# A change to a kernel

A Trainium2 kernel in Tile. Each change is traced through the code before it is run; then its result is given, and at the end why.

## The inputs

From the reference program:

~~~python
D_MODEL = 1024
BATCH = 1
SEQ = 512
DEPTH = 1
EPS = 1e-6
GLA_HEADS = 4
GLA_HDK = 48
GLA_HDV = 96
GLA_DK = GLA_HEADS * GLA_HDK
GLA_DV = GLA_HEADS * GLA_HDV
GLA_LR = 16
GLA_TAU = 16.0
GLA_CHUNK = 64
SB_HEADS = 6
SB_HD = 64
SB_W = SB_HEADS * SB_HD
SB_BLOCK = 128
POOL_WINDOWS = (2, 4, 8, 16)
POOL_GROUPS = 4
POOL_GC = 64
POOL_W = POOL_GROUPS * POOL_GC
POOL_MAX = 16
D_MIX = GLA_DV + SB_W + POOL_W
PROJ_SIZES = (GLA_DK, GLA_DK, GLA_DV, GLA_DV, GLA_LR, SB_W, SB_W, SB_W, POOL_W)
D_PROJ = GLA_DK * 2 + GLA_DV * 2 + GLA_LR + SB_W * 3 + POOL_W
MOE_GROUPS = 4
MOE_EPG = 8
N_EXPERTS = MOE_GROUPS * MOE_EPG
MOE_TOPK = 2
D_EXPERT = 256
PLE_DIM = 256
kernel_name = "hybrid_gla_stickbreak_pool_hmoe"
_drawn_inputs = setup_inputs
def setup_inputs(seed: int = 0) -> dict:
    key = jax.random.key(seed)
    ks = jax.random.split(key, 24)
    L, D = DEPTH, D_MODEL
    nrm = lambda k, shape, s: jax.random.normal(k, shape, jnp.float32) * s
    gain = lambda k, shape: 1.0 + 0.02 * jax.random.normal(k, shape, jnp.float32)
    return {
        "x": nrm(ks[0], (BATCH, SEQ, D), 1.0),
        "p": nrm(ks[1], (DEPTH, BATCH, SEQ, PLE_DIM), 1.0),
        "norm1_g": gain(ks[2], (L, D)),
        "w_in": nrm(ks[3], (L, D, D_PROJ), D ** -0.5),
        "gla_w_lr2": nrm(ks[4], (L, GLA_LR, GLA_DK), GLA_LR ** -0.5),
        "gla_b_lr": nrm(ks[5], (L, GLA_DK), 0.1),
        "gla_norm_g": gain(ks[6], (L, GLA_HDV)),
        "pool_w": nrm(ks[7], (L, POOL_GROUPS, POOL_GC, POOL_GC), POOL_GC ** -0.5),
        "pool_scale": gain(ks[8], (L, POOL_W)),
        "w_out": nrm(ks[9], (L, D_MIX, D), D_MIX ** -0.5),
        "norm2_g": gain(ks[10], (L, D)),
        "router_group_w": nrm(ks[11], (L, D, MOE_GROUPS), D ** -0.5),
        "router_group_b": nrm(ks[12], (L, MOE_GROUPS), 0.01),
        "router_exp_w": nrm(ks[13], (L, D, N_EXPERTS), D ** -0.5),
        "router_exp_b": nrm(ks[14], (L, N_EXPERTS), 0.01),
        "exp_w_gate": nrm(ks[15], (L, N_EXPERTS, D, D_EXPERT), D ** -0.5),
        "exp_w_up": nrm(ks[16], (L, N_EXPERTS, D, D_EXPERT), D ** -0.5),
        "exp_w_down": nrm(ks[17], (L, N_EXPERTS, D_EXPERT, D), D_EXPERT ** -0.5),
        "ple_norm_g": gain(ks[18], (L, D)),
        "ple_gate_w": nrm(ks[19], (L, D, D), D ** -0.5),
        "ple_gate_b": nrm(ks[20], (L, D), 0.01),
        "ple_proj_w": nrm(ks[21], (L, PLE_DIM, D), PLE_DIM ** -0.5),
        "final_norm_g": gain(ks[22], (D,)),
    }
def setup_inputs(seed=0):
    import zlib
    import numpy as np
    out = dict(_drawn_inputs(seed))
    spreads = {}
    factors = {'gla_norm_g': 14.157,
     'pool_scale': 11.63,
     'router_group_b': 8.0,
     'router_exp_b': 18.707,
     'ple_norm_g': 64.0,
     'ple_gate_b': 64.0,
     'final_norm_g': 8.01,
     'norm2_g': 4.388}
    for name, (base, spread) in spreads.items():
        noise = np.random.default_rng([zlib.crc32(name.encode()), seed]).standard_normal(out[name].shape)
        drawn = base * np.exp(spread * noise) if base else spread * noise
        out[name] = __import__('jax').numpy.asarray(drawn.astype(out[name].dtype))
    for name, factor in factors.items():
        out[name] = (out[name] * factor).astype(out[name].dtype)
    return out
~~~

## The kernel

This version passes the check below. Parts that the changes do not touch are left out, as marked.

~~~python
from contextlib import ExitStack, nullcontext
import concourse.bass as bass
import concourse.tile as tile
from concourse import mybir
from concourse._compat import with_exitstack
F32 = mybir.dt.float32
F32R = mybir.dt.float32r
BF = mybir.dt.bfloat16
I32 = mybir.dt.int32
U32 = mybir.dt.uint32
U8 = mybir.dt.uint8
AF = mybir.ActivationFunctionType
ALU = mybir.AluOpType
PSUM = bass.MemoryType.PSUM
P = 128
S = 512
D = 1024
NT = S // P
KC = D // P
EPS = 1e-6
NWP = 5
WO_EARLY = (4, 5, 6, 7)
WO_LATE = (3, 0, 1, 2)
W_IN = (384, 400, 384, 384, 256, 384, 384)
FILL = (8, 3, 0, 1, 0, 1, 0, 1, 0, 1, 1, 1, 4, 2, 2, 2, 9)
PLE = (5, 1, 1, 1, 1, 1, 2, 2, 2, 2, 2, 2, 2, 2, 2)
PLE_LAST = 4
AHEAD = 3
NR, NL = 4, 9
CLEAR = (7, 8, 9, 10)
CAP = 64
def bcast(ap, parts=P):
    return bass.AP(tensor=ap.tensor, offset=ap.offset, ap=[[0, parts]] + [list(a) for a in ap.ap])
class Banks:
    USES = {"pj": (0, 1, 2), "z": (3, 4, 5, 6), "po": (7,),
            "pe": (0, 1, 2), "gu": (0, 1), "dn": (2, 3), "sc": (4, 5), "s4": (4, 5, 2, 3), "pg": (0, 1, 2, 3),
            "xt": (6,), "ht": (7,), "dp": (2, 3), "z3": (4, 5, 6)}
    def __init__(self, pool):
        self.pool, self.n = pool, {}
    def __call__(self, name, use):
        i = self.n[use] = self.n.get(use, -1) + 1
        banks = self.USES[use]
        return self.pool.tile([P, 512], F32, name=name, tag=f"b{banks[i % len(banks)]}")
def rsqrt_cols(nc, pool, ms, n, tag, K):
    r = pool.tile([P, n], F32, name=tag, tag=tag, bufs=2)
    nc.gpsimd.tensor_tensor(r, ms, K["mhalf"][:, :n], ALU.pow)
    return r
def split(nc, h, l, src):
    nc.scalar.activation(h, src, AF.Copy)
    nc.vector.tensor_tensor(l, src, h.bitcast(F32), ALU.subtract)
def out_proj(nc, K, mixh, mixl, hf, t, ks):
    p = K["ps"]("po", "pj")
    n = 0
    ts_, hs = slice(t * P, (t + 1) * P), slice(hf * 512, hf * 512 + 512)
# ... lines 55 to 63 left out
def mixers(ctx, tc, A, K, dbg):
    nc = tc.nc
    V, SC, PE, G = nc.vector, nc.scalar, nc.tensor, nc.gpsimd
    ident, mix, ps = K["ident"], K["mix"], K["ps"]
    sv = mix.tile([P, NT, 512], F32, name="sv", tag="m0")[:, :, :384]
    chunk = {}
    for i, js in ((3, (2, 3)), (1, (4, 5)), (2, (6, 7))):
        m = mix.tile([P, len(js), 2, S], F32R, name="mx", tag=f"m{i}")
# ... lines 72 to 76 left out
    pp = pctx.enter_context(tc.tile_pool(name="proj", bufs=1, side="left"))
    gectx = ExitStack()
    ge = gectx.enter_context(tc.tile_pool(name="ge", bufs=1, side="right"))
    gqT = ge.tile([P, 2, S], F32, name="gqT")
    gkT = ge.tile([P, 2, S], F32, name="gkT")
    gv = ge.tile([P, NT, 384], F32, name="gv")
    gs = ge.tile([P, NT, 384], F32, name="gs")
    sp = ge.tile([P, NT, 256], F32, name="sp")
    ntri = ge.tile([P, P], F32R, name="ntri")
    nones = ge.tile([P, P], F32R, name="nones")
    cum = ge.tile([P, P], F32R, name="cum")
    mask = ge.tile([P, 64], F32, name="mask")
    wlr2 = ge.tile([P, 256], F32, name="wlr2")
    wpool = ge.tile([P, 2, P], F32, name="wpool")
    pcol = ge.tile([P, 5], F32, name="pcol")
    pcorr = ge.tile([P, 2, 16], F32, name="pcorr")
    gng = ge.tile([P, 384], F32, name="gng")
    sbctx = ExitStack()
    sb = sbctx.enter_context(tc.tile_pool(name="sb", bufs=1, side="right"))
    half = lambda name: sb.tile([P, 16 + S], F32, name=name, tag="half", bufs=4)
    sqk = {}
    skl = K["eu"].tile([P, 3, S], F32R, name="skl", tag="u7")
    en = [0]
    def e_tile():
        n, en[0] = en[0] % 6, en[0] + 1
        return (gs, gv)[n // 3].rearrange("p t n -> p (t n)")[:, 512 * (n % 3):512 * (n % 3) + 512]
    def pj():
        return ps("pj", "pj")
    def pz():
        return ps("z", "z")
    xh = [pp.tile([P, S], F32R, name=f"xh{i}") for i in range(KC)]
    xl = [pp.tile([P, S], F32R, name=f"xl{i}") for i in range(KC)]
    g1 = pp.tile([P, KC], F32, name="g1")
    nc.scalar.dma_start(g1, A["norm1_g"])
    wp = []
    zeros = K["eu"].tile([P, 2048], F32, name="zero", tag="u6")
    G.memset(zeros[:, 256:], 0.0)
    def load_w(upto):
        with tc.high_priority() if len(wp) > 3 else nullcontext():
            while len(wp) < min(upto, 28):
                j, k0 = len(wp) // 4, 2 * (len(wp) % 4)
                raw = pp.tile([P, 2, 400], F32, name="wraw", tag="wraw", bufs=3)[:, :, :W_IN[j]]
# ... lines 119 to 123 left out
                w = pp.tile([P, 2, 2, 400], F32R, name="wp", tag="wp", bufs=NWP)[:, :, :, :W_IN[j]]
                split(nc, w[:, 0], w[:, 1], raw)
                wp.append(w)
    def piece(j, k):
        load_w(4 * j + k // 2 + NWP)
        w = wp[4 * j + k // 2]
        return w[:, 0, k % 2], w[:, 1, k % 2]
    xr = []
    for k in range(KC):
        tag, n = ("half", 4) if k < 7 else ("a", 2)
        xr.append(e_tile() if k < 3 else sb.tile([P, S], F32, name="xr", tag=tag, bufs=n))
# ... lines 135 to 144 left out
    with tc.issue_after(ld.ins):
        nc.sync.dma_start(ident, A["ident"])
        tri = sb.tile([P, 1280], F32, name="tri", tag="tl", bufs=2)[:, :256]
# ... lines 148 to 154 left out
    onec = pp.tile([P, 1], F32, name="onec")
    V.memset(onec, 1.0)
    ms = pp.tile([P, NT], F32, name="ms")
    rs = pp.tile([P, NT], F32, name="rs")
    R = pp.tile([P, S], F32, name="R")
    def warm(n):
        V.memset(zeros[:, :256], 0.0)
        z = zeros.bitcast(BF)[:, :512]
        p = pj()
        for _ in range(n):
            PE.matmul(p, z[:, :P], z, start=True, stop=True)
    def rms_cols():
        pm = ps("pm", "po")
        for t in range(NT):
            PE.matmul(pm[:, t:t + 1], xr[0][:, t * P:(t + 1) * P], onec, start=True, stop=True)
        V.tensor_scalar(ms, pm[:, :NT], 1.0 / D, EPS, ALU.mult, ALU.add)
        G.tensor_tensor(rs, ms, K["mhalf"][:, :NT], ALU.pow)
    def rms_row():
        pr = ps("pr", "po")
        for t in range(NT):
            PE.transpose(pr[:, t * P:(t + 1) * P], rs[:, t:t + 1].to_broadcast([P, P]), ident)
        SC.activation(R, pr, AF.Copy)
    def proj_T(j, blocks, at={}):
        p = [pj() for _ in blocks]
        n = 0
# ... lines 180 to 186 left out
        def rest():
            for (_, out, scale), q in zip(blocks, p):
                if isinstance(out, list):
                    for i, o in enumerate(out):
                        V.tensor_tensor(o, q[64 * i:64 * i + 64], R[64 * i:64 * i + 64], ALU.mult)
                elif scale is None:
                    V.tensor_tensor(out, q, R, ALU.mult)
                else:
                    V.scalar_tensor_tensor(out, q, scale, R, ALU.mult, ALU.mult)
        return rest
    def proj_tok(j, out, at={}, lr=None):
        p = [pz() if j == 1 else pj() for _ in range(3)] + [ps("po", "po") if j == 6 else pz()]
        n = 0
# ... lines 200 to 211 left out
    def sb_head(h, out):
# ... lines 213 to 215 left out
        th = sb.tile([P, 1280], F32R, name="th", tag="th", bufs=2)
        tl = sb.tile([P, 1280], F32R, name="tl", tag="tl", bufs=2)
        a = out[i0] = sb.tile([P, 1280], F32, name="a", tag="a", bufs=2)
        below = None
        def parts(o, n, t):
            V.tensor_copy(th[:, o:o + n], t[:, :n])
            V.tensor_tensor(tl[:, o:o + n], t[:, :n], th[:, o:o + n].bitcast(F32), ALU.subtract)
# ... lines 223 to 277 left out
    def pool_mix(c, u):
        w = [sb.tile([P, 1280], F32, name="pw", tag=("a", "tl")[c], bufs=2)[:, :16 + S] for _ in range(2)]
# ... lines 280 to 296 left out
    def log_sigmoid(out, x, tmp):
        SC.activation(tmp, x, AF.Abs)
        SC.activation(tmp, tmp, AF.Exp, scale=-1.0)
        SC.activation(tmp, tmp, AF.Ln, bias=1.0)
        V.scalar_tensor_tensor(out, x, 0.0, tmp, ALU.min, ALU.subtract)
    def gate_decay():
        for t in range(NT):
            p = pz()[:, :256]
            r = slice(32 * t, 32 * t + 32)
            PE.matmul(p, lrT[r], wlr2[r], start=True, stop=True)
            log_sigmoid(sp[:, t], p, e_tile()[:, :256])
    def gate_silu(t):
        tmp, sig = (gl.tile([P, 384], F32, name=n, tag=n, bufs=2) for n in ("tmp", "sig"))
        log_sigmoid(sig, gs[:, t, :], tmp)
        SC.activation(sig, sig, AF.Exp)
        G.tensor_tensor(gs[:, t, :], gs[:, t, :], gng, ALU.mult)
        G.tensor_tensor(gs[:, t, :], gs[:, t, :], sig, ALU.mult)
    def qk(j, *which, at={}):
        src = [half("sq")[:, :S] for _ in which]
        out = proj_T(j, [(i, x, 0.125 if kind == "q" else None) for x, (i, kind, c) in zip(src, which)], at)
        def rest():
            out()
            for x, (i, kind, c) in zip(src, which):
                if c not in sqk:
                    sqk[c] = K["eu"].tile([P, 4, S], F32R, name="sqk", tag=f"u{4 + c}")
# ... lines 322 to 366 left out
    for k in WO_EARLY:
        w = K["wo"][k] = K["eu"].tile([P, 2, D], F32R, name="wo", tag=f"u{k}")
        for hf in range(2):
            raw = pp.tile([P, 2, 400], F32, name="wraw", tag="wraw", bufs=3).rearrange("p k n -> p (k n)")[:, :512]
# ... lines 371 to 375 left out
    hp = ctx.enter_context(tc.tile_pool(name="hp", bufs=1, side="left"))
    h1 = K["h1"] = [hp.tile([P, D], F32, name=f"h1_{t}") for t in range(NT)]
# ... lines 378 to 380 left out
    def fill(n):
        for _ in range(n):
            next(parts, None)
    gctx = ExitStack()
    gl = gctx.enter_context(tc.tile_pool(name="gl", bufs=1, side="right"))
    E1 = gl.tile([P, 2, S], F32, name="E1")
    spl, sph = (gl.tile([P, NT, 256], F32R, name="sp2", tag=tag) for tag in ("E2", "E3"))
    kot = sp
    spf = sp.rearrange("p t n -> p (t n)")
    att = [gl.tile([P, NT, 64], F32, name=f"att{h}") for h in range(4)]
    ST = mix.tile([P, 2, 7, 96], F32, name="ST", tag="m0")
    o = gv
    oms = gl.tile([P, NT, 4], F32, name="oms")
# ... lines 394 to 410 left out
    E2, E3 = (gl.tile([P, 2, S], F32, name=tag, tag=tag) for tag in ("E2", "E3"))
# ... lines 412 to 419 left out
    for c in range(2):
        for i in range(2):
            p = ps("pa", "z")
            r0 = 64 * i
            for t in range(NT):
                for par in range(2):
                    n = slice(t * P + 64 * par, t * P + 64 * par + 64)
                    PE.matmul(p[64 * par:64 * par + 64, t * 64:t * 64 + 64], E2[r0:r0 + 64, c, n], gqT[r0:r0 + 64, c, n],
                              start=True, stop=True)
            V.copy_predicated(att[2 * c + i], causal, p[:, :256].rearrange("p (t n) -> p t n", t=NT))
    for t in range(NT):
        p = pz()
        for c in range(2):
            PE.transpose(p[:, c * P:(c + 1) * P], E3[:, c, t * P:(t + 1) * P], ident)
        SC.activation(kot[:, t, :], p[:, :256], AF.Copy)
    fill(FILL[1])
# ... lines 436 to 441 left out
    for n in range(7):
        t, r = n // 2, slice(64 * (n % 2), 64 * (n % 2) + 64)
        p = ps("pkv", "z").rearrange("p (c n) -> p c n", c=2)
        for c in range(2):
            for i in range(2):
                PE.matmul(p[64 * i:64 * i + 64, c, :96], kot[r, t, c * P + 64 * i:c * P + 64 * i + 64],
                          gv[r, t, 192 * c + 96 * i:192 * c + 96 * i + 96], start=True, stop=True)
        for c in range(2):
            if n == 0:
                V.tensor_copy(ST[:, c, 0], p[:, c, :96])
            else:
                V.scalar_tensor_tensor(ST[:, c, n], ST[:, c, n - 1], E1[:, c, n * 64 + 63:n * 64 + 64], p[:, c, :96],
                                       ALU.mult, ALU.add)
        fill(FILL[2 + n])
    def heads(t):
        p = pz()
        for h in range(4):
            for par in range(2):
                r = slice(64 * par, 64 * par + 64)
                PE.matmul(p[r, 96 * h:96 * h + 96], att[h][r, t], gv[r, t, 96 * h:96 * h + 96],
                          start=(h == 0), stop=False, skip_group_check=True)
        for h in range(4):
            for par in range(2):
# ... lines 465 to 467 left out
                PE.matmul(p[64 * par:64 * par + 64, 96 * h:96 * h + 96], gq2[i][:, c, n * 64:n * 64 + 64], ST[:, c, n - 1],
                          start=False, stop=False, skip_group_check=True)
        SC.activation(o[:, t, :], p[:, :384], AF.Copy)
        for h in range(4):
            SC.activation(spf[:, (h % 2) * 96:(h % 2) * 96 + 96], p[:, 96 * h:96 * h + 96], AF.Square, accum_out=oms[:, t, h:h + 1])
        V.tensor_scalar(oms[:, t], oms[:, t], 1.0 / 96, EPS, ALU.mult, ALU.add)
        ors = rsqrt_cols(nc, gl, oms[:, t], 4, "ors", K)
        V.tensor_tensor(hv(o[:, t]), hv(o[:, t]), ors[:, :, None].to_broadcast([P, 4, 96]), ALU.mult)
        V.tensor_tensor(o[:, t], gs[:, t], o[:, t], ALU.mult)
    def finish(t):
        p = ps("pt", "z")
        for c in range(3):
            PE.transpose(p[:, c * P:(c + 1) * P], o[:, t, c * P:(c + 1) * P], ident)
        pv = p[:, :384].rearrange("p (c n) -> p c n", c=3)
        ts_ = slice(t * P, (t + 1) * P)
        SC.activation(m[:, :, 0, ts_], pv[:, :2], AF.Copy)
        SC.activation(mixh[2][:, ts_], pv[:, 2], AF.Copy)
        V.tensor_tensor(m[:, :, 1, ts_], pv[:, :2], m[:, :, 0, ts_].bitcast(F32), ALU.subtract)
        V.tensor_tensor(mixl[2][:, ts_], pv[:, 2], mixh[2][:, ts_].bitcast(F32), ALU.subtract)
# ... lines 487 to 489 left out
    m = mix.tile([P, 2, 2, S], F32R, name="mx", tag="m0")
# ... lines 491 to 503 left out
def body(tc, A, out, dbg=None, stage=9):
    nc = tc.nc
    G = nc.gpsimd
    with ExitStack() as ctx:
        K = {}
        per = ctx.enter_context(tc.tile_pool(name="per", bufs=1, side="left"))
        K["mix"] = ctx.enter_context(tc.tile_pool(name="mix", bufs=1, side="right"))
        K["ident"] = per.tile([P, P], F32, name="ident")
        K["mhalf"] = per.tile([P, 16], F32, name="mhalf")
        G.memset(K["mhalf"], -0.5)
        K["eu"] = ctx.enter_context(tc.tile_pool(name="eu", bufs=1, side="left"))
        K["ps"] = Banks(ctx.enter_context(tc.tile_pool(name="ps", bufs=1, space=PSUM)))
        nc.scalar.preload_act_table_set("natural_log_exp_and_others")
        K["dram"] = ctx.enter_context(tc.tile_pool(name="dram", bufs=1, space=bass.MemoryType.DRAM))
        K["yd"] = K["dram"].tile([2 * S, D], F32, name="yd")
# ... lines 519 to 521 left out
def ffn(ctx, tc, A, K, mixh, mixl, out, dbg, stage):
    nc = tc.nc
    V, SC, PE, G = nc.vector, nc.scalar, nc.tensor, nc.gpsimd
    AX = mybir.AxisListType.X
    ident, mix = K["ident"], K["mix"]
    dram, yd = K["dram"], K["yd"]
    ul = ctx.enter_context(tc.tile_pool(name="ul", bufs=1, side="left"))
    cw = ctx.enter_context(tc.tile_pool(name="cw", bufs=1, side="left"))
    mw = ctx.enter_context(tc.tile_pool(name="mw", bufs=1, side="left"))
    ur = ctx.enter_context(tc.tile_pool(name="ur", bufs=1, side="right"))
    h1 = K["h1"]
    ring = [(ul, f"u{i}") for i in range(3, NL)] + [(K["eu"], f"u{k}") for k in WO_EARLY]
    ring += [(ul, "u2")] + [(ur, f"u{i}") for i in range(NR)]
    raw_slots = ring[NL - 4], (ul, "u2")
    wo_slots = [(ul, "u0"), (ul, "u1"), (mix, "m1"), (mix, "m2")]
    ring += wo_slots[:2]
    slot_of = {}
    def unit(dt, shape, slot=None):
        slot = slot or ring.pop(0)
        u = slot[0].tile(shape, dt, name="unit", tag=slot[1])
        slot_of[id(u)] = slot, u
        return u
    def free(*us):
        ring.extend(slot_of[id(u)][0] for u in us)
    def big(n, dt=F32, shape=(P, D)):
        return mw.tile(list(shape), dt, name="big", tag=f"big{n}")
    def xt_half(hf, dt=F32):
        return mw.tile([P, 4, P], dt, name="xT", tag=f"xT{hf}")
    order = ExitStack()
    order.enter_context(tc.manual_schedule(engines={mybir.EngineType.SP}))
    g2c = cw.tile([P, KC], F32, name="g2c")
    rw = cw.tile([P, KC, 36], F32, name="rw", tag="rw")
    rb = mw.tile([P, 36], F32, name="rb")
    cm = cw.tile([P, 3, P], BF, name="cm")
    io = cw.tile([P, 104], F32, name="io")
    g3c = cw.tile([P, KC], F32, name="g3c")
    stri, ones, identb = cm[:, 0], cm[:, 1], cm[:, 2]
    iota32, iota64 = io[:, 0:32], io[:, 32:96]
    cmf = cw.tile([P, 448], F32, name="cmf", tag="cmf")[:, :384]
    ps = K["ps"]
    wo = K["wo"]
    def load_wo():
        raws = [unit(F32, [P, 2, D], slot) for slot in raw_slots]
        for i, k in enumerate(WO_LATE):
            raw = raws[i // 2][:, i % 2]
            nc.sync.dma_start(raw, A["w_out"][k])
            wo[k] = unit(F32R, [P, 2, D], wo_slots[i])
            SC.activation(wo[k][:, 0], raw, AF.Copy)
            (V if i >= 2 else G).tensor_tensor(wo[k][:, 1], raw, wo[k][:, 0].bitcast(F32), ALU.subtract)
    def part(hf, t, ks):
        for _ in out_proj(nc, K, mixh, mixl, hf, t, ks):
            pass
    slab, loads = {}, []
    def load_units(m=96):
        while ring and m and len(slab) < 96:
            n, m = len(slab), m - 1
            n = n - n % 6 + (0, 3, 1, 4, 2, 5)[n % 6]
            slab[n] = unit(F32, [P, 2048])
            loads.append(nc.sync.dma_start(slab[n], A["w_exp"][n // 3, n % 3]).ins)
            if len(loads) > AHEAD:
                tc.add_manual_dep(loads[-1], loads[-1 - AHEAD].name,
                                  mybir.DependencyInfo(mybir.DependencyClass.Sync, mybir.DependencyReason.DATA))
# ... lines 584 to 588 left out
    nc.sync.dma_start(io, A["iotas"])
    nc.sync.dma_start(g3c, A["ple_norm_c"])
    load_units(3)
    nc.sync.dma_start(rb, bcast(A["router_b"]))
    load_units(2)
    pl_in, eo, kept = [], [], []
    def ple_load():
        pl_in.extend((big(0), unit(F32, [P, 2, D])))
        nc.sync.dma_start(pl_in[0], A["pT"])
        nc.sync.dma_start(pl_in[1], A["ple_proj_w"])
    def ple_steps():
        pT, pW = pl_in
        for j in range(8):
            t, hf = j // 2, j % 2
            p = ps("pe", "sc" if j < 7 else "gu")
            for c in range(2):
                for k in range(2):
# ... lines 606 to 608 left out
                    if c == k == 1:
                        kept.append((t, hf, p))
                        ple_out()
                    yield
    def ple_out():
        while kept and kept[0][0] // 2 < len(eo):
            t, hf, p = kept.pop(0)
            SC.activation(eo[t // 2][:, t % 2, hf * 512:hf * 512 + 512], p, AF.Copy)
    ple_left = ple_steps()
    def ple(n):
        for _ in range(n):
            next(ple_left, None)
    V.tensor_copy(cm.rearrange("p a b -> p (a b)"), cmf)
    V.tensor_tensor(rw, rw, g2c[:, :, None].to_broadcast([P, KC, 36]), ALU.mult)
    tnd = dram.tile([S, D], F32, name="tnd")
    Ab = mw.tile([P, NT, 32], BF, name="Ab")
    pr_ = cw.tile([P, 448], F32, name="pr", tag="cmf")
    posA = pr_[:, :128].rearrange("p (t e) -> p t e", t=NT)
    Rt = pr_[:, 128:].bitcast(BF).rearrange("p (t i c) -> p t i c", t=NT, i=16)
    V.tensor_copy(Rt[:, :, :, 6:8], io[:, 96:104].rearrange("p (t o c) -> p t o c", t=NT, o=1).to_broadcast([P, NT, 16, 2]))
    gp = mw.tile([P, NT, 8], F32, name="gp")
    V.memset(gp, -3.0e38)
    def small(name, n, dt=F32, bufs=2):
        return mw.tile([P, n], dt, name=name, tag=name, bufs=bufs)
    def zt(name):
        return ps(name, "z")
    rt_in, rt_r = {}, {}
    def route_in(t, hf):
        if hf == 0:
            rt_in[t] = small("ms2", 2), {}, ps("pl", "po")
        ms2, hT, pl = rt_in[t]
        hs = slice(hf * 512, hf * 512 + 512)
        p = zt("xt")
        for k in range(4):
            PE.transpose(p[:, k * P:(k + 1) * P], h1[t][:, (4 * hf + k) * P:(4 * hf + k + 1) * P], ident)
        hT[hf] = xt_half(hf)
        SC.activation(hT[hf].rearrange("p k n -> p (k n)"), p, AF.Copy)
        junk = mw.tile([P, 512], BF, name="junk", tag="hidT")
        SC.activation(junk, h1[t][:, hs], AF.Square, accum_out=ms2[:, hf:hf + 1])
    def logits(t, hf):
        ms2, hT, pl = rt_in[t]
        for k in range(4 * hf, 4 * hf + 4):
            PE.matmul(pl[:, :36], hT[hf][:, k % 4], rw[:, k], start=(k == 0), stop=(k == KC - 1))
    def route(t):
# ... lines 653 to 655 left out
        r = rt_r[t] = rsqrt_cols(nc, mw, ms, 1, f"rs2{t}", K)
        tn = big(t % 2)
        SC.activation(tn, h1[t], AF.Copy, scale=r)
        nc.scalar.dma_start(tnd[t * P:(t + 1) * P, :], tn)
        yield
# ... lines 661 to 675 left out
        V.tensor_tensor(pr.rearrange("p (g e) -> p g e", g=4), lg.rearrange("p (g e) -> p g e", g=4),
                        oh[:, :, None].to_broadcast([P, 4, 8]), ALU.mult)
        yield
        V.tensor_reduce(ein, pr.rearrange("p (g e) -> p e g", g=4), AX, ALU.add)
# ... lines 680 to 693 left out
    def position(t):
        pp = ps("pp", "z3" if t > 1 else "z")
        for j in range(t):
            PE.matmul(pp[:, :32], ones, Ab[:, j], start=(j == 0), stop=False)
        PE.matmul(pp[:, :32], stri, Ab[:, t], start=(t == 0), stop=True)
        V.scalar_tensor_tensor(posA[:, t], Ab[:, t], -1024.0, pp[:, :32], ALU.mult, ALU.add)
    def weights(t, g8, e8, id2, c0):
# ... lines 701 to 715 left out
        V.scalar_tensor_tensor(cw, c0, wk[:, 0:1], c1, ALU.mult, ALU.add)
        rt = lambda i: Rt[:, t, :, 2 * i:2 * i + 2]
        pe = lambda a: a.rearrange("p (i e) -> p i e", e=2)
        V.tensor_copy(rt(0), pe(cw))
        V.tensor_tensor(pe(c0), pe(cw), rt(0), ALU.subtract)
# ... lines 721 to 724 left out
    def run(steps, n=99):
        for _ in range(n):
            if next(steps, 0) == 0:
                return False
        return True
    with tc.manual_schedule(engines={mybir.EngineType.PE}):
        for hf in range(2):
            part(hf, 0, WO_LATE[:2])
        for n in range(len(halves) - 1):
            part(halves[n][1], halves[n][0], WO_LATE[2:] if n < 2 else WO_LATE)
            if n >= 2:
                logits(*halves[n - 2])
# ... lines 737 to 749 left out
        with tc.manual_schedule(engines={mybir.EngineType.DVE}):
# ... lines 751 to 755 left out
            run(last_part)
        ring.extend(((mix, "m3"), (mix, "m1"), (mix, "m2")))
        for hf in range(2):
            route_in(NT - 1, hf)
        logits(NT - 1, 0)
    if dbg:
        for t in range(NT):
            dbg(f"h1{t}", h1[t])
        dbg("posA", posA.rearrange("p t e -> p (t e)"))
    if stage < 2:
        return
    Dm = {}
    SL = mw.tile([P, 4, 10], F32, name="SL")
    wsl = mw.tile([P, 16], F32, name="wsl")
    idx = mw.tile([P, 16], I32, name="idx")
    idy = mw.tile([P, 16], I32, name="idy")
    xg2 = mix.tile([P, 2, D], F32, name="xg", tag="m0")
# ... lines 773 to 775 left out
    def slot_sums(i, c0, c1):
        p = ps("sl", "ht")
        for t in range(NT):
            PE.matmul(p[:, c0:c1], Dm[i][:, t].rearrange("p e s -> p (e s)"), Rt[:, t, i, c0:c1], start=(t == 0), stop=(t == NT - 1))
        V.tensor_copy(SL[:, i % 4, c0:c1], p[:, c0:c1])
    def one_hot(i, t):
        if t == 0:
            Dm[i] = mw.tile([P, NT, 2, 64], BF, name="Dm", tag="Dm")
        V.tensor_tensor(Dm[i][:, t], iota64[:, None, :].to_broadcast([P, 2, 64]),
                        posA[:, t, 2 * i:2 * i + 2, None].to_broadcast([P, 2, 64]), ALU.is_equal)
    def fetch(i):
        slot_sums(i, 6 if i < 2 else 0, 8 if i < 2 else 10)
        V.scalar_tensor_tensor(idx[:, i:i + 1], SL[:, i % 4, 6:7], 1024.0, SL[:, i % 4, 7:8], ALU.add, ALU.add)
        G.indirect_dma_start(out=xg[i % 2], out_offset=None, in_=tnd,
                             in_offset=bass.IndirectOffsetOnAxis(ap=idx[:, i:i + 1], axis=0),
                             bounds_check=S - 1, oob_is_err=False)
    def slots_of(i):
        for t in range(NT):
            one_hot(i, t)
        fetch(i)
    def slot_weights(i):
        if i < 2:
            slot_sums(i, 0, 10)
        no = small("no", 1)
        V.tensor_tensor(no, SL[:, i % 4, 6:7], SL[:, i % 4, 7:8], ALU.add)
        for e in range(2):
            r = slice(64 * e, 64 * e + 64)
            V.tensor_reduce(wsl[r, i:i + 1], SL[r, i % 4, :6].rearrange("p (c e) -> p e c", e=2)[:, e], AX, ALU.add)
            V.scalar_tensor_tensor(idy[r, i:i + 1], SL[r, i % 4, 8 + e:9 + e], 1024.0, no[r], ALU.add, ALU.add)
    def hot_rms(t):
        for e in range(2):
            V.tensor_scalar(hot[:, t, 64 * e:64 * e + 64], iota64, posA[:, t, e:e + 1], rt_r[t], ALU.is_equal, ALU.mult)
    x0 = []
    def spread(t):
        if t == 0:
            x0.extend(ps("x0", "dp") for _ in range(2))
        for c in range(KC):
            PE.matmul(x0[c // 4][:, c % 4 * P:(c % 4 + 1) * P], h1[t][:, c * P:(c + 1) * P], hot[:, t],
                      start=(t == 0 and c % 4 == 0), stop=(t == NT - 1), skip_group_check=True)
    def gather_T(i, hf):
        xTs[i, hf] = xt_half(hf)
        if i == 0:
            p = x0[hf]
        else:
            p = ps("xt", "dn" if hf else "xt")
            for k in range(4):
                PE.transpose(p[:, k * P:(k + 1) * P], xg[i % 2][:, (4 * hf + k) * P:(4 * hf + k + 1) * P], ident)
        V.tensor_tensor(xTs[i, hf], p.rearrange("p (a b) -> p a b", a=4),
                        g2c[:, 4 * hf:4 * hf + 4, None].to_broadcast([P, 4, P]), ALU.mult)
    hid_, out_, DTs = {}, {}, {}
    def gate_up(i, between):
        w = [[slab[6 * i + 3 * e + j] for j in range(3)] for e in range(2)]
# ... lines 828 to 834 left out
        sg, hid = mw.tile([P, 256], F32, name="sg", tag="hidT"), cw.tile([P, 256], F32, name="hid", tag="rw")
# ... lines 836 to 839 left out
    def onehot_T(i):
        pD = ps("pD", "xt").bitcast(BF)[:, :512].rearrange("p (t n) -> p t n", t=NT)
        for t in range(NT):
            PE.transpose(pD[:, t], Dm[i][:, t].rearrange("p e s -> p (e s)"), identb)
        DTs[i] = xt_half(0, F32R)
        SC.activation(DTs[i], pD, AF.Copy)
    def down(i, behind=lambda n: None):
        w, hid = hid_[i]
        pT = ps("ht", "ht")[:, :256].rearrange("p (f n) -> p f n", f=2)
        hT = mw.tile([P, 2, P], F32, name="hidT", tag="hidT")
        for f in range(2):
            PE.transpose(pT[:, f], hid[:, f * P:(f + 1) * P], ident)
        SC.activation(hT, pT, AF.Copy)
        behind(0)
        o = out_[i] = []
        if i < 15:
            o = big(1)
        for hf in range(2):
            dn = ps("dn", "dn")
            for f in range(2):
                for e in range(2):
                    PE.matmul(dn[64 * e:64 * e + 64], hT[:, f, 64 * e:64 * e + 64],
                              w[e][2][:, 1024 * f + 512 * hf:1024 * f + 512 * hf + 512],
                              start=(f == 0), stop=(f == 1))
            if i < 15:
                SC.activation(o[:, 512 * hf:512 * hf + 512], dn, AF.Copy)
                continue
            if hf == 0:
                o2 = unit(F32R, [P, 4, 512])
            oh, ol = o2[:, 2 * hf], o2[:, 2 * hf + 1]
            SC.activation(oh, dn, AF.Copy)
            V.tensor_tensor(ol, dn, oh.bitcast(F32), ALU.subtract)
            o.append((oh, ol))
            behind(1 + hf)
        if i < 15:
            G.indirect_dma_start(out=yd, out_offset=bass.IndirectOffsetOnAxis(ap=idy[:, i:i + 1], axis=0), in_=o, in_offset=None,
                                 bounds_check=2 * S - 1, oob_is_err=False)
    def scatter(j):
        t, hf = j // 2, j % 2
        sc = ps("sc", "sc")
        for q in range(2):
            PE.matmul(sc, DTs[15][:, t], out_[15][hf][q], start=(q == 0), stop=(q == 1))
        y = h1[t][:, 512 * hf:512 * hf + 512]
        return lambda: V.tensor_tensor(y, y, sc, ALU.add)
    gr, gw = [], {}
    def gate_load(j):
        gr.append(unit(F32, [P, 4, 512]))
        nc.sync.dma_start(gr[j], A["ple_gate_w"][j])
    def gate_part(k, hf):
        hs = slice(hf * 512, hf * 512 + 512)
        return gr[2 * hf + k // 4][:, k % 4], gw[k][:, 0, hs], gw[k][:, 1, hs]
    def gate_hi(k, hf):
        if hf == 0:
            gw[k] = unit(F32R, [P, 2, D])
        raw, h, _ = gate_part(k, hf)
        SC.activation(h, raw, AF.Copy, scale=g3c[:, k:k + 1])
    def gate_lo(k, hf):
        raw, h, l = gate_part(k, hf)
        V.scalar_tensor_tensor(l, raw, g3c[:, k:k + 1], h.bitcast(F32), ALU.mult, ALU.subtract)
        if k % 4 == 3:
            free(gr[2 * hf + k // 4])
    order.enter_context(tc.manual_schedule(engines={mybir.EngineType.PE}))
    load_units(1)
    with tc.manual_schedule(engines={mybir.EngineType.DVE}):
        run(steps[0])
        for t in (0, 1):
            hot_rms(t)
        logits(NT - 1, 1)
        run(steps[1], 3)
        position(NT - 2)
        spread(0)
        run(steps[1], 2)
        hot_rms(NT - 2)
# ... lines 913 to 920 left out
        for hf in range(2):
# ... lines 922 to 925 left out
    def first():
        with tc.manual_schedule(engines={mybir.EngineType.DVE}):
            fetch(1)
            steps = [weights(t, *chosen[t]) for t in (NT - 2, NT - 1)]
            for w in steps:
                run(w, 1)
            for w in steps:
                run(w)
        with tc.issue_after(K["exp"].ins):
            SC.preload_act_table_set("silu_and_others")
    ov = {}
    def beyond():
        cws = mw.tile([P, NT, 32], F32, name="cws", tag="Dm")
        cwe = cws.rearrange("p t (i e) -> p t i e", e=2)
        V.tensor_tensor(cwe, Rt[:, :, :, 0:2], Rt[:, :, :, 2:4], ALU.add)
        V.tensor_tensor(cwe, cwe, Rt[:, :, :, 4:6], ALU.add)
        V.scalar_tensor_tensor(cws, posA, CAP - 1024.0, cws, ALU.is_ge, ALU.mult)
        om = mw.tile([P, 1], BF, name="om")
        omx = small("omx", 1)
        V.tensor_reduce(omx, cws, mybir.AxisListType.XY, ALU.max)
        V.tensor_scalar(om, omx, 0.0, None, ALU.is_gt)
        ov.update(cws=cws, om=om)
    def count_beyond():
        on = ov["on"] = mw.tile([1, 1], I32, name="on")
        po = ps("pov", "xt")
        PE.matmul(po[:1, :1], ov["om"], ones[:, :1], start=True, stop=True)
        V.tensor_copy(on, po[:1, :1])
    def between(i):
        def go(k):
            if i == 0 and k == 0:
                first()
            if k == (0 if i else KC - 1) and i + 2 < 16:
                slots_of(i + 2)
            if k == 4 and i < 2:
                for t in range(NT):
                    one_hot(i, t)
            if k == (2 if i > 1 else 6):
                slot_weights(i)
            if k == 3:
                free(slab[6 * i], slab[6 * i + 3])
                load_units()
            if i == 15 and k == 5:
                onehot_T(i)
            if i == 15 and k == 6:
                beyond()
        return go
    ys = []
    def add_y(t, rs=(0, 1)):
        for r in rs:
            (G if t else V).tensor_tensor(h1[t], h1[t], ys[t][:, r], ALU.add)
    def load_y(t):
        ys.append(unit(F32, [P, 2, D]))
        nc.sync.dma_start(ys[t], yd.rearrange("(r n) d -> n r d", r=2)[t * P:(t + 1) * P])
    ends = ExitStack()
    for i in range(16):
        if i == 14:
            ends.enter_context(tc.manual_schedule(engines={mybir.EngineType.Activation, mybir.EngineType.DVE}))
        gate_up(i, between(i))
        free(slab[6 * i + 1], slab[6 * i + 4])
        if i == 15:
            break
        if i in (3, 7):
            eo.append(unit(F32, [P, 2, D]))
            ple_out()
        load_units()
# ... lines 991 to 993 left out
        if i > 0:
            ple(PLE[i])
        down(i, lambda n: gather_T(i + 1, 0))
        free(slab[6 * i + 2], slab[6 * i + 5])
        load_units()
        if i == 14:
            gate_load(0)
            load_y(0)
            gate_load(1)
            load_y(1)
            gate_load(2)
            gate_load(3)
            rows = mix.tile([P, 2, D], F32, name="rows", tag="m0")
            nc.sync.dma_start(rows[:, 0], bcast(A["ple_gate_b"]))
            load_y(2)
            nc.sync.dma_start(rows[:, 1], bcast(A["final_norm_g"]))
            load_y(3)
    free(slab[92], slab[95])
    def mean_sq(ms, m):
        if ms is None:
            ms = small("ms", 1)
            V.tensor_scalar(ms, m, 1.0 / D, EPS, ALU.mult, ALU.add)
        else:
            V.scalar_tensor_tensor(ms, m, 1.0 / D, ms, ALU.mult, ALU.add)
        return ms
    hT, rh = {}, {}
    def turn(t, hf):
        if hf == 0:
            hT[t] = unit(F32R, [P, 2, D], slot_of[id(ys[t])][0])
        p = ps("xt", "xt" if hf else "ht")
        for k in range(4):
            PE.transpose(p[:, k * P:(k + 1) * P], h1[t][:, (4 * hf + k) * P:(4 * hf + k + 1) * P], ident)
        hs = slice(hf * 512, hf * 512 + 512)
        SC.activation(hT[t][:, 0, hs], p, AF.Copy)
        return lambda: V.tensor_tensor(hT[t][:, 1, hs], p, hT[t][:, 0, hs].bitcast(F32), ALU.subtract)
    def rms(t):
        m2 = small("pm", 2)
        for hf in range(2):
            SC.activation(junk[:, hf], h1[t][:, hf * 512:hf * 512 + 512], AF.Square, accum_out=m2[:, hf:hf + 1])
        ms = mean_sq(mean_sq(None, m2[:, 0:1]), m2[:, 1:2])
        rh[t] = rsqrt_cols(nc, mw, ms, 1, "rsp", K)
    def prep(t):
        for hf in range(2):
            turn(t, hf)()
        rms(t)
    def gate(t, p, k, hs, ab, start, stop):
        ks = slice(k * P, k * P + P)
        for n, (a, b) in enumerate(ab):
            PE.matmul(p, hT[t][:, a, ks], gw[k][:, b, hs], start=start and n == 0, stop=stop and n == len(ab) - 1)
    def finish(t, pieces, first=lambda j, p, hs: None):
        m, ms, ot = small("lm", 4), None, unit(F32, [P, D], ov_slots[t % 2])
        h3 = [h3s[:, 2 * (t % 2) + hf] for hf in range(2)]
        for j, (hf, c, n, p) in enumerate(pieces):
            hs = slice(hf * 512 + c, hf * 512 + c + n)
            first(j, p, hs)
            g = h3[hf][:, c:c + n]
            V.scalar_tensor_tensor(g, p, rh[t], rows[:, 0, hs], ALU.mult, ALU.add)
            SC.activation(g, g, AF.Sigmoid)
            V.tensor_tensor(g, g, eo[t // 2][:, t % 2, hs], ALU.mult)
            V.tensor_tensor(g, g, h1[t][:, hs], ALU.add)
            SC.activation(junk[:, hf, c:c + n], g, AF.Square, accum_out=m[:, j:j + 1])
            V.tensor_tensor(ot[:, hs], g, rows[:, 1, hs], ALU.mult)
            ms = mean_sq(ms, m[:, j:j + 1])
        r = rsqrt_cols(nc, mw, ms, 1, "rsl", K)
        SC.activation(ot[:, :384], ot[:, :384], AF.Copy, scale=r)
        nc.scalar.dma_start(out[t * P:(t + 1) * P, :384], ot[:, :384])
        V.tensor_scalar(ot[:, 384:], ot[:, 384:], r, None, ALU.mult)
        nc.sync.dma_start(out[t * P:(t + 1) * P, 384:], ot[:, 384:])
    def last(t, at={}):
        def products(j, p, hs):
            for k in range(KC):
                at.get((j, k), int)()
                gate(t, p, k, hs, ((0, 0), (0, 1), (1, 0)), k == 0, k == KC - 1)
        pieces = [(0, 0, 512), (1, 0, 512)] if t < NT - 1 else [(0, 0, 512), (1, 0, 256), (1, 256, 256)]
        finish(t, [(hf, c, n, ps("pg", "pg")[:, :n]) for hf, c, n in pieces], products)
    def tail(sums=None):
        for t in range(NT):
            at = {}
            if t + 1 < NT:
                at[1, 1 if t else 6] = lambda: prep(t + 1)
            if sums and t + 2 < NT:
                at[0, 0] = lambda: add_y(t + 2)
                at[1, 5] = lambda: sums(t + 2)
            last(t, at)
    def sums(t):
        for hf in range(2):
            scatter(2 * t + hf)()
    def behind_down(n):
        if n == 0:
            SC.preload_act_table_set("sigmoid_and_others")
            for k in range(4):
                gate_hi(k, 0)
            for k in range(3):
                gate_lo(k, 0)
        if n < 2:
            add_y(0, (n,))
    down(15, behind_down)
    ple(PLE_LAST)
    for f in [scatter(hf) for hf in range(2)]:
        f()
    gate_lo(3, 0)
    lo = [turn(0, hf) for hf in range(2)]
    free(pl_in[1])
    add_y(1)
    for f in lo:
        f()
    second = [scatter(2 + hf) for hf in range(2)]
    for k in range(4, KC):
        gate_hi(k, 0)
        gate_lo(k, 0)
    for k in range(KC):
        gate_hi(k, 1)
        gate_lo(k, 1)
    for f in second:
        f()
    count_beyond()
    ov_slots = ring[:3]
    junk, h3s = (unit(F32, shape, slot) for shape, slot in zip(([P, 2, 512], [P, 4, 512]), ring[3:]))
    rms(0)
    tail(sums)
    ends.close()
    order.close()
    n_over = nc.values_load(ov["on"][0:1, 0:1], min_val=0, max_val=P)
    def overflow():
        ocd = dram.tile([32, P, NT], F32, name="ocd")
        for t in range(NT):
            nc.sync.dma_start(ocd.rearrange("e p t -> p e t")[:, :, t], ov["cws"][:, t])
        with tc.For_i(0, 32, 1) as e:
            w = [unit(F32, [P, 2048], ov_slots[j]) for j in range(3)]
            for j in range(3):
                nc.sync.dma_start(w[j], A["w_exp"][bass.ds(e, 1), j].rearrange("o p n -> (o p) n"))
            oc = mw.tile([P, NT], F32, name="oc")
            nc.sync.dma_start(oc, ocd[bass.ds(e, 1)].rearrange("o p n -> (o p) n"))
            for t in range(NT):
                xr = big(0)
                nc.sync.dma_start(xr, tnd[t * P:(t + 1) * P, :])
                xT = [xt_half(hf) for hf in range(2)]
                for hf in range(2):
                    p = ps("xt", "xt")
                    for k in range(4):
                        PE.transpose(p[:, k * P:(k + 1) * P], xr[:, (4 * hf + k) * P:(4 * hf + k + 1) * P], ident)
                    V.tensor_tensor(xT[hf], p.rearrange("p (a b) -> p a b", a=4),
                                    g2c[:, 4 * hf:4 * hf + 4, None].to_broadcast([P, 4, P]), ALU.mult)
                gu = ps("gu", "gu")
                for k in range(KC):
                    PE.matmul(gu, xT[k // 4][:, k % 4], w[k // 4][:, 512 * (k % 4):512 * (k % 4) + 512], start=(k == 0), stop=(k == KC - 1))
                sg, hid = mw.tile([P, 256], F32, name="sg", tag="hidT"), cw.tile([P, 256], F32, name="hid", tag="rw")
                SC.activation(sg, gu[:, :256], AF.Silu)
                V.scalar_tensor_tensor(hid, sg, oc[:, t:t + 1], gu[:, 256:], ALU.mult, ALU.mult)
                pT = ps("ht", "ht")[:, :256].rearrange("p (f n) -> p f n", f=2)
                hT = mw.tile([P, 2, P], F32, name="hidT", tag="hidT")
                for f in range(2):
                    PE.transpose(pT[:, f], hid[:, f * P:(f + 1) * P], ident)
                SC.activation(hT, pT, AF.Copy)
                for hf in range(2):
                    dn = ps("dn", "dn")
                    for f in range(2):
                        PE.matmul(dn, hT[:, f], w[2][:, 1024 * f + 512 * hf:1024 * f + 512 * hf + 512],
                                  start=(f == 0), stop=(f == 1))
                    y = h1[t][:, 512 * hf:512 * hf + 512]
                    V.tensor_tensor(y, y, dn, ALU.add)
    with tc.If(n_over > 0):
        overflow()
        prep(0)
        tail()
def pack(inp):
    import numpy as np
# ... lines 1161 to 1165 left out
    d["xT"] = np.ascontiguousarray(x.T.reshape(KC, P, S))
    cols = lambda v: np.ascontiguousarray(v.reshape(-1, P).T)
    d["norm1_g"] = cols(g["norm1_g"])
    w = g["w_in"][0]
    sizes = (192, 192, 384, 384, 16, 384, 384, 384, 256)
    parts, off = [], 0
    for s in sizes:
        parts.append(w[:, off:off + s])
        off += s
    gq, gk, gvw, gow, glr, sq, sk, svw, pu = parts
    def pad48(a):
        return np.pad(a.reshape(-1, 4, 48), ((0, 0), (0, 0), (0, 16))).reshape(-1, 256)
    blk = lambda a, i: a[:, i * P:(i + 1) * P]
    head = lambda a, h: a[:, 48 * h:48 * h + 48]
    piece = lambda a, i: a[:, 144 + 16 * i:160 + 16 * i]
    gla = [head(gq, 0), piece(gq, 0), head(gq, 1), piece(gq, 1), head(gk, 0), piece(gk, 0), head(gk, 1), piece(gk, 1),
           head(gq, 2), piece(gq, 2), head(gk, 2), piece(gk, 2)]
# ... lines 1183 to 1201 left out
    d["gla_g"] = np.tile(g["gla_norm_g"].reshape(-1), 4)
    i = np.arange(P)
    same = (i[:, None] // 64) == (i[None, :] // 64)
# ... lines 1205 to 1233 left out
    d["w_exp"] = ex.reshape(32, 3, P, 2048)
    d["ident"] = np.eye(P, dtype=f)
    return d
_NAMES = ("x", "p", "norm1_g", "w_in", "gla_w_lr2", "gla_b_lr", "gla_norm_g", "pool_w", "pool_scale", "w_out",
          "norm2_g", "router_group_w", "router_group_b", "router_exp_w", "router_exp_b", "exp_w_gate", "exp_w_up",
          "exp_w_down", "ple_norm_g", "ple_gate_w", "ple_gate_b", "ple_proj_w", "final_norm_g")
def kernel(**inputs):
    import numpy as np
    import concourse.bacc as bacc
    from concourse.bass_utils import run_bass_kernel_spmd
    nc = bacc.Bacc("TRN2", target_bir_lowering=False, num_devices=1)
    packed = pack({n: inputs[n] for n in _NAMES})
    arrays, A = {}, {}
    for n, a in packed.items():
        a = np.ascontiguousarray(a)
        arrays[f"in_{n}_dram"] = a
        A[n] = nc.dram_tensor(f"in_{n}_dram", a.shape, mybir.dt.from_np(a.dtype), kind="ExternalInput").ap()
    out = nc.dram_tensor("out_0_dram", (S, D), F32, kind="ExternalOutput").ap()
    with tile.TileContext(nc, schedule_with_timeline_sim=True) as tc:
        body(tc, A, out)
    r = run_bass_kernel_spmd(nc, [arrays], core_ids=[0])
    return r.results[0]["out_0_dram"].reshape(1, S, D)
~~~

## The check

Each version is built for the chip and then run in the instruction-level simulator with its race detector on. The run must end, and the outputs must be finite and agree with the reference within bounds. A version can fail by a data race, a semaphore race, a deadlock, NaN or inf, wrong values, a read of memory that it has not written, or a refusal by the build. The simulator fills memory that was never written with NaN and refuses most reads of bytes that still belong to an earlier tile. Tile gives a tile its slot at its first write; tiles of one tag take their slots in the order in which the code first writes them, while other ready work may be reordered; a deadlock over slots is found when the kernel is built.

## Change 1, to the kernel above

~~~diff
--- before.py
+++ after.py
@@ -896,8 +896,6 @@
     def gate_lo(k, hf):
         raw, h, l = gate_part(k, hf)
         V.scalar_tensor_tensor(l, raw, g3c[:, k:k + 1], h.bitcast(F32), ALU.mult, ALU.subtract)
-        if k % 4 == 3:
-            free(gr[2 * hf + k // 4])
     order.enter_context(tc.manual_schedule(engines={mybir.EngineType.PE}))
     load_units(1)
     with tc.manual_schedule(engines={mybir.EngineType.DVE}):
@@ -972,7 +970,7 @@
     ys = []
     def add_y(t, rs=(0, 1)):
         for r in rs:
-            (G if t else V).tensor_tensor(h1[t], h1[t], ys[t][:, r], ALU.add)
+            V.tensor_tensor(h1[t], h1[t], ys[t][:, r], ALU.add)
     def load_y(t):
         ys.append(unit(F32, [P, 2, D]))
         nc.sync.dma_start(ys[t], yd.rearrange("(r n) d -> n r d", r=2)[t * P:(t + 1) * P])
@@ -1005,9 +1003,7 @@
             gate_load(3)
             rows = mix.tile([P, 2, D], F32, name="rows", tag="m0")
             nc.sync.dma_start(rows[:, 0], bcast(A["ple_gate_b"]))
-            load_y(2)
             nc.sync.dma_start(rows[:, 1], bcast(A["final_norm_g"]))
-            load_y(3)
     free(slab[92], slab[95])
     def mean_sq(ms, m):
         if ms is None:
@@ -1026,6 +1022,18 @@
         hs = slice(hf * 512, hf * 512 + 512)
         SC.activation(hT[t][:, 0, hs], p, AF.Copy)
         return lambda: V.tensor_tensor(hT[t][:, 1, hs], p, hT[t][:, 0, hs].bitcast(F32), ALU.subtract)
+    x0T = []
+    def turn_first(hf):
+        if hf == 0:
+            x0T.append(unit(F32, [P, 2, D], slot_of[id(ys[0])][0]))
+        p = ps("xt", "xt" if hf else "ht")
+        for k in range(4):
+            PE.transpose(p[:, k * P:(k + 1) * P], h1[0][:, (4 * hf + k) * P:(4 * hf + k + 1) * P], ident)
+        V.tensor_tensor(x0T[0][:, 0, hf * 512:hf * 512 + 512].rearrange("p (a b) -> p a b", a=4),
+                        p.rearrange("p (a b) -> p a b", a=4),
+                        g3c[:, 4 * hf:4 * hf + 4, None].to_broadcast([P, 4, P]), ALU.mult)
+    def gate_first(p, k, hf):
+        PE.matmul(p, x0T[0][:, 0, k * P:(k + 1) * P], gr[2 * hf + k // 4][:, k % 4], start=(k == 0), stop=(k == KC - 1))
     def rms(t):
         m2 = small("pm", 2)
         for hf in range(2):
@@ -1059,25 +1067,26 @@
         nc.scalar.dma_start(out[t * P:(t + 1) * P, :384], ot[:, :384])
         V.tensor_scalar(ot[:, 384:], ot[:, 384:], r, None, ALU.mult)
         nc.sync.dma_start(out[t * P:(t + 1) * P, 384:], ot[:, 384:])
-    def last(t, at={}):
+    def last(t, at={}, unsplit=False):
         def products(j, p, hs):
             for k in range(KC):
                 at.get((j, k), int)()
-                gate(t, p, k, hs, ((0, 0), (0, 1), (1, 0)), k == 0, k == KC - 1)
+                if unsplit:
+                    gate_first(p, k, j)
+                else:
+                    gate(t, p, k, hs, ((0, 0), (0, 1), (1, 0)), k == 0, k == KC - 1)
         pieces = [(0, 0, 512), (1, 0, 512)] if t < NT - 1 else [(0, 0, 512), (1, 0, 256), (1, 256, 256)]
         finish(t, [(hf, c, n, ps("pg", "pg")[:, :n]) for hf, c, n in pieces], products)
-    def tail(sums=None):
+    def tail():
         for t in range(NT):
-            at = {}
-            if t + 1 < NT:
-                at[1, 1 if t else 6] = lambda: prep(t + 1)
-            if sums and t + 2 < NT:
-                at[0, 0] = lambda: add_y(t + 2)
-                at[1, 5] = lambda: sums(t + 2)
-            last(t, at)
+            last(t, {(1, 1): lambda: prep(t + 1)} if t + 1 < NT else {})
     def sums(t):
         for hf in range(2):
             scatter(2 * t + hf)()
+    def split_gate(ks, hf):
+        for k in ks:
+            gate_hi(k, hf)
+            gate_lo(k, hf)
     def behind_down(n):
         if n == 0:
             SC.preload_act_table_set("sigmoid_and_others")
@@ -1092,25 +1101,35 @@
     for f in [scatter(hf) for hf in range(2)]:
         f()
     gate_lo(3, 0)
-    lo = [turn(0, hf) for hf in range(2)]
+    for hf in range(2):
+        turn_first(hf)
     free(pl_in[1])
+    second = [scatter(2 + hf) for hf in range(2)]
     add_y(1)
-    for f in lo:
-        f()
-    second = [scatter(2 + hf) for hf in range(2)]
-    for k in range(4, KC):
-        gate_hi(k, 0)
-        gate_lo(k, 0)
-    for k in range(KC):
-        gate_hi(k, 1)
-        gate_lo(k, 1)
     for f in second:
         f()
-    count_beyond()
+    split_gate(range(4, KC), 0)
     ov_slots = ring[:3]
-    junk, h3s = (unit(F32, shape, slot) for shape, slot in zip(([P, 2, 512], [P, 4, 512]), ring[3:]))
+    junk, h3s = big(0, F32, (P, 2, 512)), unit(F32, [P, 4, 512], ring[2])
+    del ring[:3]
     rms(0)
-    tail(sums)
+    def first_done():
+        free(*gr)
+        for t in range(2, NT):
+            load_y(t)
+        sums(2)
+    def rest_split():
+        split_gate(range(KC), 1)
+        count_beyond()
+    last(0, {(0, 6): lambda: prep(1), (0, 7): rest_split}, unsplit=True)
+    first_done()
+    for t in range(1, NT):
+        at = {}
+        if t + 1 < NT:
+            at[1, 1] = lambda: prep(t + 1)
+        if t + 2 < NT:
+            at[1, 5] = lambda: sums(t + 2)
+        last(t, at)
     ends.close()
     order.close()
     n_over = nc.values_load(ov["on"][0:1, 0:1], min_val=0, max_val=P)
@@ -1125,7 +1144,7 @@
             oc = mw.tile([P, NT], F32, name="oc")
             nc.sync.dma_start(oc, ocd[bass.ds(e, 1)].rearrange("o p n -> (o p) n"))
             for t in range(NT):
-                xr = big(0)
+                xr = big(1)
                 nc.sync.dma_start(xr, tnd[t * P:(t + 1) * P, :])
                 xT = [xt_half(hf) for hf in range(2)]
                 for hf in range(2):
~~~

### Trace

1. The hunks in order.
   - `gate_lo` loses `free(gr[...])`, so the four raw gate slots stay out of `ring`.
   - `add_y` always runs on VectorE.
   - At i == 14, `load_y(2)` and `load_y(3)` go.
   - New `turn_first`/`gate_first`: `x0T` in the slot of `ys[0]`, banks 6 and 7, F32 matmuls against raw `gr`.
   - `last` gains `unsplit`; `tail` loses its `sums` hooks; `split_gate` is new.
   - The main sequence is reordered: `ov_slots = ring[:3]`, `junk` in tag `big0`, `h3s` in `ring[2]`, `del ring[:3]`, then `first_done`, `rest_split` and an explicit loop over t = 1..3.
   - In `overflow`, `xr` moves from `big(0)` to `big(1)`.

2. Ring count. The printed slots are ul u0..u8 (9), eu (4), ur (4) and m1, m2, m3 (3), 20 in all. After the frees of i = 14, slabs 90..95, `pl_in[1]`, `eo[0]` and `eo[1]` hold 9, so 11 are free. The old code takes 8 there (4 gate, 4 y) and leaves 3. The six slabs of i = 15 come back, giving 9. Then `gw[0..3]`, `o2` and `gw[4..7]` take 9, and the frees of `pl_in[1]` and four `gr` give 5. That matches the old `ring[:3]` plus two in `ring[3:]`, so the count holds.

3. The same count after the change. Six are taken at i = 14, leaving 5; with the slabs, 11. `gw[0..3]` and `o2` take the first 5. The remainder is 90, 93, 91, 94, 92, 95, then `pl_in[1]` after its free. `split_gate(range(4, KC), 0)` takes 90, 93, 91, 94. The ring is then [92, 95, pl], exactly three. No pop meets an empty ring: `first_done` frees four `gr` before two `load_y` pops.

4. `gate_lo` and the late free. Do `gr` slots get reused while still read? `gate_first` reads `gr[0..3]` within `last(0, ...)`, and `gate_hi`/`gate_lo` for hf = 1 read `gr[2]` and `gr[3]` in `rest_split`, at (0,7). `free(*gr)` sits after that in `first_done`, so the new `ys[2]` and `ys[3]` follow all readers in program order, and Tile's release orders them. Closed.

5. `turn_first`. `x0T` takes the slot of `ys[0]`, whose last reads are `add_y(0, (0,))` and `add_y(0, (1,))` in `behind_down`, traced earlier. Its first write, the VectorE multiply from PSUM, covers both 512-column halves before the products. VectorE may read PSUM with one PSUM input, and `g3c` is SBUF. The products are F32 against F32, K = 128, N = 512, one bank. The scaling by `g3c` sits on the x side instead of the weight side, which is the same sum. Legal and consistent.

6. Interleaving in `last(0)`. PE order at j = 0: k = 0..5, then `prep(1)` (transposes to banks 6 and 7), k = 6, `rest_split` with `count_beyond` (bank 6), k = 7. The accumulators are `pg` in banks 0 and 1. Transposes elsewhere do not clear `has_written` there, since the Trainium skill's PSUM page limits a `first_mm` clear to one bank and its quadrants. `h1[1]` has had `add_y(1)` and `second` before `prep(1)`. `gw[*][:, :, 512:]` is written in `rest_split`, before t = 1 uses it. No circular wait shows among these.

7. `junk = big(0, F32, (P, 2, 512))`: 4 KiB per partition, the size of other `big` tiles. The earlier tenant of `big0` is `pl_in[0]`, last read by `ple(PLE_LAST)`, before `rms(0)`. Does a later tile claim `big0`? `overflow` did through `xr = big(0)`; the diff moves that to `big(1)`, last held by `o` of down(14). So `junk` stays alive for the `tail()` inside the If.

8. `h3s` gets `ring[2]`, and `ov_slots = ring[:3]` gives `ov_slots[2]` = `ring[2]` too. Is the shared slot harmless? In the main path `finish` uses only `ov_slots[t % 2]`, entries 0 and 1, so no clash there. But `overflow` has `w = [unit(F32, [P, 2048], ov_slots[j]) for j in range(3)]`, and j = 2 opens a new tile in the tag of `h3s`.

9. Lifetimes on that tag, in program order:
   - `h3s` is written by `finish(0..3)` in the main path.
   - `w[2]` is first written by `nc.sync.dma_start(w[j], ...)` in the loop of `overflow()`.
   - `h3s` is accessed again by `finish(0..3)` from `tail()` after `overflow()`, through `h3 = [h3s[:, 2 * (t % 2) + hf] ...]`.

   All unit pools have bufs=1. The release of `h3s` depends on all its accessors, the last being in the If's `tail()`. The write of `w[2]` needs that release. The `tail()` adds to `h1`, which `overflow` updates through `w[2]`, and it is traced later on the same engines. So `w[2]` waits for `tail()`, and `tail()` waits for the expert products of `w[2]`: a cycle. Whether the If is taken at run time is irrelevant, because slots are assigned at the build.

10. Does the old code have this shape? There `ov_slots` are `gr[0]`, `pl_in[1]` and `gr[1]`, all dead, and `junk`/`h3s` use `ring[3:]`, which `overflow` never names. `ot` in `ov_slots[0]` and `[1]` is a fresh tile at each `finish`. So the overlap is new.

11. Remaining place: the y sums. Old hook: `at[0, 0] = lambda: add_y(t + 2)`. New calls of `add_y`: `add_y(0, (n,))` twice and `add_y(1)`. `first_done` does `load_y(2)`, `load_y(3)` and `sums(2)`; the loop calls `sums(3)`. Nothing reads `ys[2]` or `ys[3]`. `h1[2]` and `h1[3]` would miss the rows scattered to `yd` by blocks 0 to 14, so tokens 256 to 511 would be finite and wrong. This second fault is certain once the kernel runs.

12. Ranking. Two faults are found. The slot cycle on `ring[2]` between `h3s` and the `w[2]` of `overflow` is met when slots are assigned, before any value is computed. The missing `add_y(2)` and `add_y(3)` would show only after a complete run. The forecast is a deadlock over slots at the build; wrong values in the lower half of the output are the result to expect should the builder let the reuse through.

Verdict before the run: it deadlocks (chance of passing: 2 in 100).

### Result

The version deadlocked.

~~~text
DeadlockException: Deadlock detected!
Tile unit_4541 (needed by I-4527, BassTileLoopBlock from kernel.py::1140) is waiting for a slot of tag 'u1' of pool 'ul' (bufs=1); all of that tag's slots are held by unit_4094.
If the tiles on a line above must be live at the same time, raise bufs= for their tag or give some of them another tag.
  line 1271, in kernel: with tile.TileContext(nc, schedule_with_timeline_sim=True) as tc:
~~~

## Trying a fix

Steps 8 and 9 found it: unit_4094 is `h3s`, unit_4541 is `w[2]`, and tag 'u1' of 'ul' is `ring[2]`. The third `ov_slots` entry must be dead after the main path; the slot of `gr[2]` is. Step 11's missing sums are restored too.

~~~diff
--- before.py
+++ after.py
@@ -1110,5 +1110,5 @@
         f()
     split_gate(range(4, KC), 0)
-    ov_slots = ring[:3]
+    ov_slots = ring[:2]
     junk, h3s = big(0, F32, (P, 2, 512)), unit(F32, [P, 4, 512], ring[2])
     del ring[:3]
@@ -1118,4 +1118,5 @@
         for t in range(2, NT):
             load_y(t)
+        ov_slots.append(ring.pop(0))
         sums(2)
     def rest_split():
@@ -1127,4 +1128,5 @@
         at = {}
         if t + 1 < NT:
+            at[0, 0] = lambda: add_y(t + 1)
             at[1, 1] = lambda: prep(t + 1)
         if t + 2 < NT:
~~~

`free(*gr)` returns four slots, the two `load_y` calls take two, and one more goes to `w[2]`, whose earlier tenant `gr[2]` has no later reader. `add_y(2)` and `add_y(3)` run before `prep(2)` and `prep(3)`. No tile or tag is added, so the space total stays. The remaining risk is a further fault in the reordered tail, hidden behind the deadlock; a pass is likely. Chance of passing: 88 in 100.

The patched version passed the check.

The pass confirms that the slot cycle is gone once `w[2]` has the slot of `gr[2]`; the patched version was not run on a chip. The patch cures the fault. It gives up no part of the change: the slot it takes stood unused in `ring`. The slot of `gr[3]`, left there too, would also do. No run tested the `add_y` hunk alone, so the need for it rests on the code.

## Why change 1 failed

With bufs=1, a new tile waits until the last user of the tile in its slot is done, as the message's waiting line shows. A tile used before a block, and again after it by work that depends on what the block computes, therefore cannot lend its slot to a tile inside it. Before the change, `junk` and `h3s` came from `ring[3:]`, which the three entries of `ov_slots` did not touch.

On a chip. The build stops while the instructions are being ordered, so no program exists and nothing reaches a chip.

The trace in hindsight. The forecast of a deadlock was right. Steps 8 and 9 decided it. The recount of steps 2 and 3 holds: 20 slots, 9 held, 11 free, then three left before `ov_slots` is taken.

Step 9 has one false phrase, "The `tail()` adds to `h1`". `finish` runs `V.tensor_tensor(g, g, h1[t][:, hs], ALU.add)`, which reads `h1` and writes `g`, a part of `h3s`; the cycle stands. Step 5 says that the first write of `x0T` covers both halves; each call of `turn_first` writes one half, and the two calls together cover both before the products, so its conclusion stands.

Step 11's second fault, no `add_y` for t = 2 and 3, was not reached by the failing version, whose build stopped first. The patched version lacks it: the loop now calls `add_y(t + 1)` at t = 1 and 2, before `prep(t + 1)`.

To carry over. When slots are handed out by position from a shared list, check each entry kept for a later block against every tile that is used both before and after that block.
